# A change to a kernel

A Trainium2 kernel in raw Bass for eight cores. Each change is traced through the code before it is run; then its result is given, and at the end why.

## The inputs

From the reference program:

~~~python
D_MODEL = 1024
BATCH = 4
SEQ = 8192
DEPTH = 2
A_WIDTH = D_MODEL // 2
CONV_WIDTH = 3
B_WIDTH = D_MODEL // 2
POOL_WINDOWS = (2, 4, 8, 16)
B_GROUPS = len(POOL_WINDOWS)
B_GROUP_DIM = B_WIDTH // B_GROUPS
EVEN_IN = 4 * A_WIDTH + 2 * B_WIDTH
EVEN_MIX = A_WIDTH + B_WIDTH
C_WIDTH = D_MODEL
C_HEADS = 8
C_HEAD_DIM = C_WIDTH // C_HEADS
CHUNK = 128
ODD_IN = 3 * C_WIDTH
N_EVEN = (DEPTH + 1) // 2
N_ODD = DEPTH // 2
EPS = 1e-6
def setup_inputs(seed: int = 0) -> dict:
    key = jax.random.key(seed)
    ks = jax.random.split(key, 16)
    f32 = jnp.float32
    nrm = lambda k, shape, s: jax.random.normal(k, shape, f32) * s
    return {
        "x": nrm(ks[0], (BATCH, SEQ, D_MODEL), 1.0),
        "pre_norm": 1.0 + nrm(ks[1], (DEPTH, D_MODEL), 0.05),
        "post_norm": 1.0 + nrm(ks[2], (DEPTH, D_MODEL), 0.05),
        "even_w_in": nrm(ks[3], (N_EVEN, D_MODEL, EVEN_IN), D_MODEL ** -0.5),
        "even_conv_w": nrm(ks[4], (N_EVEN, CONV_WIDTH, A_WIDTH), CONV_WIDTH ** -0.5),
        "even_pool_w": nrm(ks[5], (N_EVEN, B_GROUPS, B_GROUP_DIM, B_GROUP_DIM), B_GROUP_DIM ** -0.5),
        "even_pool_scale": 1.0 + nrm(ks[6], (N_EVEN, B_WIDTH), 0.1),
        "even_w_out": nrm(ks[7], (N_EVEN, EVEN_MIX, D_MODEL), EVEN_MIX ** -0.5),
        "odd_w_in": nrm(ks[8], (N_ODD, D_MODEL, ODD_IN), D_MODEL ** -0.5),
        "odd_ln_g": 1.0 + nrm(ks[9], (N_ODD, C_WIDTH), 0.05),
        "odd_ln_b": nrm(ks[10], (N_ODD, C_WIDTH), 0.02),
        "odd_w_s": nrm(ks[11], (N_ODD, C_HEADS, CHUNK, CHUNK), CHUNK ** -0.5),
        "odd_b_s": 1.0 + nrm(ks[12], (N_ODD, C_HEADS, CHUNK), 0.1),
        "odd_w_out": nrm(ks[13], (N_ODD, C_WIDTH, D_MODEL), C_WIDTH ** -0.5),
    }
~~~

## The kernel

This version passes the check below. Parts that the changes do not touch are left out, as marked.

~~~python
import numpy as np
import concourse.bass as bass
import concourse.mybir as mybir
from concourse.bass_utils import run_bass_kernel_spmd
from contextlib import ExitStack
F32 = mybir.dt.float32
BF16 = mybir.dt.bfloat16
AF = mybir.ActivationFunctionType
ALU = mybir.AluOpType
NCORES = 8
D = 1024
T = 512
NT = 8
NB = 2 * NT
HAL = 16
EPS = 1e-6
NA = 115
NA2 = 256
RING = 6
def layer_of(k):
    return 0 if k < NT else 1
def _order():
    st = [("ldp", -1, 0), ("ldp", 0, 0), ("ldp", 0, 1), ("ldp", 0, 2), ("ldp", 0, 3), ("w0", 0, 0), ("w0", 0, 1),
          ("sq", -1, 0), ("var", -1, 0), ("pre", -1, 0), ("tr", -1, 0), ("w0", 0, 2)]
    for h in range(2):
        for u in (2 * h, 2 * h + 1):
            st += [("sq", 0, u)]
        st += [("var", 0, h), ("w0", 0, 3 + h)]
        for u in (2 * h, 2 * h + 1):
            st += [("pre", 0, u), ("tr", 0, u)]
    for k in range(NB):
        p, n = k - 1, k + 1
        last = n == NB
        def nxt(*kinds):
            return [] if last else [(kind, n, i) for kind, i in kinds]
        def prv(*kinds):
            return [] if p < 0 else [(kind, p, i) for kind, i in kinds]
        def prv0(*kinds):
            return prv(*kinds) if p >= 0 and layer_of(p) == 0 else []
        head = []
        if k >= 2:
# ... lines 42 to 46 left out
        mid1 = prv(("st", 0), ("ldr", 2))
        mid2 = prv(("st", 1), ("ldr", 3))
# ... lines 49 to 52 left out
        if k == 0:
            head = []
            mid1 = []
            mid2 = [("ldp", 1, 0), ("ldp", 1, 1), ("ldp", 1, 2), ("ldp", 1, 3)]
        if k == 1:
            head = [("ldr", 0, 0), ("ldr", 0, 1), ("ldp", 2, 0), ("ldp", 2, 1), ("ldp", 2, 2), ("ldp", 2, 3)]
        def out(u):
            return prv(("out", u), ("pvar", u))
        if layer_of(k) == 0:
            halo = [("A", -1, 0)] if k == 0 else []
            st += head
            if k == 0:
                st += [("plw", 0, 0), ("w0", 0, 5), ("w0", 0, 6)]
            st += halo + [("A", k, 0)] + nxt(("sq", 0), ("sq", 1)) * (k > 0) + prv0(("mix", 3))
            st += ([("B", -1, 0)] if k == 0 else []) + [("B", k, 0)]
            st += prv(("out", 0)) + [("mix", k, 0)] + nxt(("var", 0)) * (k > 0) + prv(("pvar", 0)) + [("conv", k, 0)]
            st += prv(("pst", 0)) + mid1
            if k == 0:
                st += [("w0", 0, 7), ("w0", 0, 8), ("w0", 0, 9)]
            st += ([("A", -1, 1)] if k == 0 else []) + [("A", k, 1)]
            st += (nxt(("pre", 0), ("pre", 1)) if k > 0 else []) + [("conv", k, 1)]
            st += prv(("out", 1), ("pvar", 1)) + (nxt(("sq", 2)) if k > 0 else []) + prv(("pst", 1)) + mid2
            if k == 0:
                st += [("w0", 0, 10), ("w0", 0, 11)]
# ... lines 77 to 95 left out
            st += prv(("out", 3), ("pvar", 3)) + nxt(("tr", 3)) * (k > 0) + [("conv", k, 3)] + prv(("pst", 3))
            st += nxt(("tr", 2), ("tr", 3)) * (k == 0)
            st += ([("B", -1, 3)] if k == 0 else []) + [("B", k, 3)]
            if k == 2:
                st += [("setup1", 2, 0), ("setup2", 2, 0), ("wv", 2, 0)]
            if k == NT - 1:
                st += [("wuz", k, 6), ("wuz", k, 7)]
        else:
            st += head
            st += [("V", k, 0), ("vn", k, 0)] + prv0(("mix", 3)) + nxt(("sq", 0))
            st += [("V", k, 1), ("vn", k, 1)] + nxt(("sq", 1))
            st += [("out", p, 0), ("pvar", p, 0)] + nxt(("var", 0)) + [("pst", p, 0)] + mid1
            if k == NT:
                st += [("wout1", k, 0)]
            st += [("V", k, 2), ("vn", k, 2)] + nxt(("pre", 0))
            st += [("V", k, 3), ("vn", k, 3)] + nxt(("pre", 1))
            st += [("out", p, 1), ("pvar", p, 1), ("pst", p, 1)] + mid2
            st += [("H", k, 0), ("S", k, 0), ("yh", k, 0)] + nxt(("tr", 0), ("sq", 2))
            st += [("S", k, 1), ("H", k, 1), ("yh", k, 1)] + nxt(("tr", 1), ("sq", 3))
            st += [("S", k, 2), ("H", k, 2), ("yh", k, 2)] + nxt(("var", 1))
            st += [("out", p, 2), ("pvar", p, 2)] + nxt(("pre", 2)) + [("pst", p, 2)] + mid3
            st += [("S", k, 3), ("H", k, 3), ("yh", k, 3)] + nxt(("pre", 3))
            st += [("S", k, 4), ("H", k, 4), ("yh", k, 4)] + nxt(("tr", 2))
            st += [("S", k, 5), ("H", k, 5), ("yh", k, 5)] + nxt(("tr", 3))
            st += [("out", p, 3), ("pvar", p, 3), ("pst", p, 3)]
            st += [("S", k, 6), ("H", k, 6), ("yh", k, 6)]
            st += [("S", k, 7), ("H", k, 7), ("yh", k, 7)]
    k = NB - 1
    st += [("st", k - 1, 3), ("ldr", k, 2), ("ldr", k, 3)]
    for u in range(4):
        st += [("out", k, u), ("pvar", k, u), ("pst", k, u), ("st", k, u)]
    return st
ORDER = _order()
def _numbered(kinds):
    return {s: n + 1 for n, s in enumerate(s for s in ORDER if s[0] in kinds)}
def build_nc():
    TOK = NT * T
    nc = bass.Bass("TRN2", target_bir_lowering=False, dynamic_dma_scratch_size=4096)
    dt = nc.dram_tensor
    x_d = dt("x", [TOK, D], F32, kind="ExternalInput").ap()
# ... lines 136 to 149 left out
    with es:
        def sb(name, shape, dtype):
            return es.enter_context(nc.sbuf_tensor(name, shape, dtype))
        def ps(name, shape, dtype):
            return es.enter_context(nc.psum_tensor(name, shape, dtype))
        def sem(name):
            return es.enter_context(nc.semaphore(name))
# ... lines 157 to 176 left out
        vbuf = sb("vbuf", [128, 4, D], BF16)
        tmpo = [sb(f"tmpo{i}", [128, D], F32) for i in range(2)]
        gpo = sb("gpo_sb", [128, 2, D], F32)
# ... lines 180 to 184 left out
        plw = sb("plw_bf", [128, 4, 128], BF16)
        identb = sb("identb", [128, 128], BF16)
        small = sb("small", [128, 288], F32)
        psG = [ps(f"psG{i}", [128, 2 * 512], F32) for i in range(3)]
        psO = ps("psO", [128, D], F32)
# ... lines 190 to 195 left out
        s_wv = sem("wv_in")
        s_wz = [sem(f"wz{h}_in") for h in range(8)]
        s_ones, s_zero, s_rcnt, s_ident, s_masked, s_rows, s_cterm = [
            sem(n) for n in ("ones_done", "zeroed", "rcnt_done", "ident_done", "masked", "rowsums", "cterm_done")]
        p_tr, p_ch, p_mix, p_v, p_sv, p_out = [
            sem(n) for n in ("pe_tr", "pe_chunk", "pe_mix", "pe_v", "pe_sv", "pe_out")]
        a_sq, a_xs, a_xa, a_za, a_xp, a_zp, a_vn, a_zh, a_po = [
            sem(n) for n in ("act_sq", "act_xs", "act_xa", "act_za", "act_xp", "act_zp", "act_vn", "act_zh", "act_po")]
        d_var, d_xs, d_hT, d_halo, d_h, d_g, d_c1, d_c2, d_xh, d_sum, d_pool, d_edge, d_yb, d_bn, d_agg, d_lnv, \
            d_nm, d_sv, d_uz, d_pv, d_to = [
                sem(n) for n in ("dve_var", "dve_xs", "dve_hT", "dve_halo", "dve_h", "dve_g", "dve_c1", "dve_c2",
                                 "dve_xh", "dve_sum", "dve_pool", "dve_edge", "dve_yb", "dve_bn", "dve_agg",
                                 "dve_lnv", "dve_nm", "dve_sv", "dve_uz", "dve_pv", "dve_to")]
        g_r, g_c0, g_ya, g_lr, g_yh, g_pr, g_add = [
            sem(n) for n in ("pool_r", "pool_c0", "pool_ya", "pool_lr", "pool_yh", "pool_pr", "pool_add")]
        block = es.enter_context(nc.Block())
        cwc = lambda j, i: cst[:, 16 + j * 3 + i:17 + j * 3 + i]
        pscl = lambda j: cst[:, 28 + j:29 + j]
        lngc = lambda h: cst[:, 32 + h:33 + h]
        lnbc = lambda h: cst[:, 40 + h:41 + h]
        neghalf = lambda n: cst[:, 112:112 + n]
        rcnt = lambda g: small[:, 224 + g * 16:240 + g * 16]
        identf = cst2[:, 0:128]
# ... lines 219 to 222 left out
        c_ss = lambda k, a, b: col(k, a, b)
        c_r = lambda k, a, b: col(k, 8 + a, 8 + b)
        c_var = lambda k, a, b: col(k, 4 + a, 4 + b)
        c_pss = lambda k, u: col(k, 12 + u, 13 + u)
        c_pv = lambda k, u: col(k, 16 + u, 17 + u)
        c_pr = lambda k, u: col(k, 20 + u, 21 + u)
        c_ln = lambda k, u, a, b: col(k, 24 + u * 20 + a, 24 + u * 20 + b)
        nSq, nVar, nPre, nTr, nA, nB, nV, nH, nS, nOut, nSt = [
            _numbered((kind,)) for kind in ("sq", "var", "pre", "tr", "A", "B", "V", "H", "S", "out", "st")]
        realA = {s: n + 1 for n, s in enumerate(s for s in ORDER if s[0] == "A" and s[1] >= 0)}
        realB = {s: n + 1 for n, s in enumerate(s for s in ORDER if s[0] == "B" and s[1] >= 0)}
        nXs = nSq
        parts = {"A": ("xa", "gc", "za", "gb"), "B": ("xp", "zp"), "mix": ("m",), "V": ("v0", "v1"), "H": ("z", "u"),
                 "S": ("s",), "tr": ("t",), "setup1": ("r0", "r1")}
        units, nCh = [], {}
        for s in ORDER:
            for part in (("ha",) if s[0] == "A" and s[1] < 0 else ("xp",) if s[0] == "B" and s[1] < 0
                         else parts.get(s[0], ())):
                units.append((s, part))
                if s[0] in ("A", "B", "H"):
                    nCh[s, part] = len(nCh) + 1
        number = {q: n for n, q in enumerate(units)}
        def bank(s, part):
            n = number[s, part] % 6
            return psG[n // 2][:, (n % 2) * 512:(n % 2 + 1) * 512]
        uses = [s for s in ORDER if s[0] in ("ldp", "ldr")]
        use = {s: n for n, s in enumerate(uses)}
        row = lambda kind, k, u: ring[use[kind, k, u] % RING]
        loaded = lambda kind, k, u: (s_ld[use[kind, k, u] % RING], 16 * (use[kind, k, u] // RING + 1))
        stored, out_of = {}, [0] * RING
        for s in ORDER:
            if s[0] == "st":
                r = use["ldr", s[1], s[2]] % RING
                out_of[r] += 1
                stored[s] = (s_st[r], 16 * out_of[r])
        def pso(k, u):
            return psO[:, :] if k < NB - 1 or u == 0 else psG[u - 1][:, :]
        @block.sync
        def _(e):
            e.dma_start(out=cst[:, :], in_=cst_d[:, :]).then_inc(s_cst, 16)
            e.dma_start(out=cst2[:, :], in_=cst2_d[:, :]).then_inc(s_id, 16)
            def ring_free(s):
                n = use[s] - RING
                if n < 0:
                    return
                kind, k, u = uses[n]
                if kind == "ldp":
                    e.wait_ge(a_xs, nPre["pre", k, u])
                    e.wait_ge(d_xs, nPre["pre", k, u])
                else:
                    e.wait_ge(*stored["st", k, u])
            for s in ORDER:
                kind, k, u = s
                if kind in ("ldp", "ldr"):
                    ti = max(k, 0) % NT
                    rows = HAL if k < 0 else 128
                    src = xh_d if k < 0 else (x_d if layer_of(k) == 0 else x1_d)[ti * T + u * 128:ti * T + u * 128 + 128, :]
                    ring_free(s)
                    if layer_of(k) == 1:
                        e.wait_ge(*stored["st", k - NT, u])
                    if k == 1 and kind == "ldp" and u == 0:
                        e.wait_ge(s_w0[4], 16)
                    if k == 1 and kind == "ldp" and u == 2:
                        e.wait_ge(s_w0[6], 16)
                    e.dma_start(out=row(kind, k, u)[0:rows, :], in_=src).then_inc(loaded(kind, k, u)[0], 16)
                    if s == ("ldp", 1, 3):
                        e.dma_start(out=gpo[:, :, :], in_=gpo_d.rearrange("p (l d) -> p l d", l=2)).then_inc(s_gpo, 16)
                    if s == ("ldp", 2, 3):
                        e.dma_start(out=wm, in_=wst_d[:, :]).then_inc(s_wst, 16)
                        e.dma_start(out=cterm[:, :, :], in_=bsb_d.rearrange("p (h t) -> p h t", h=8)).then_inc(s_bsb, 16)
                elif kind == "st":
                    ti = k % NT
                    dst = (x1_d if layer_of(k) == 0 else out_d)[ti * T + u * 128:ti * T + u * 128 + 128, :]
                    e.wait_ge(g_add, nOut["out", k, u])
                    e.dma_start(out=dst, in_=row("ldr", k, u)[:, :]).then_inc(stored[s][0], 16)
            for r in range(RING):
                e.wait_ge(s_st[r], 16 * out_of[r])
        @block.tensor
        def _(e):
            def bank_free(s, part):
                n = number[s, part] - 6
                if n >= 0:
                    released(*units[n])
            def released(q, part):
                if part == "ha" or part == "gc":
                    e.wait_ge(d_h, nA[q])
                elif part == "xa":
                    e.wait_ge(a_xa, nA[q])
                elif part == "za":
                    e.wait_ge(a_za, realA[q])
                elif part == "gb":
                    e.wait_ge(d_g, realA[q])
                elif part == "xp":
                    e.wait_ge(a_xp, nB[q])
                elif part == "zp":
                    e.wait_ge(a_zp, realB[q])
                elif part == "m":
                    e.wait_ge(d_yb, realB["B", q[1], q[2]])
                elif part == "v0":
                    e.wait_ge(a_vn, 2 * nV[q] - 1)
                elif part == "v1":
                    e.wait_ge(a_vn, 2 * nV[q])
                elif part == "z":
                    e.wait_ge(a_zh, nH[q])
                elif part == "u":
                    e.wait_ge(d_uz, nH[q])
                elif part == "s":
                    e.wait_ge(d_sv, nS[q])
                elif part == "t":
                    e.wait_ge(d_hT, nTr[q])
                elif part == "r0":
                    e.wait_ge(s_cterm, 4)
                elif part == "r1":
                    e.wait_ge(s_cterm, 8)
            def chunk(slot, dst, rhs):
                for dk in range(8):
                    i = e.matmul(out=dst, lhsT=Win[:, slot, dk, :], rhs=rhs[:, dk, :], start=(dk == 0), stop=(dk == 7))
                return i
            e.wait_ge(s_ident, 1)
            for s in ORDER:
                kind, k, j = s
                if kind == "tr":
                    rows = HAL if k < 0 else 128
                    xi = xs[(nXs["sq", k, j] - 1) % 4]
                    dst = bank(s, "t").bitcast(BF16)
                    e.wait_ge(a_xs, nPre["pre", k, j])
                    e.wait_ge(d_xs, nPre["pre", k, j])
                    bank_free(s, "t")
                    for dk in range(8):
# ... lines 352 to 354 left out
                elif kind in ("A", "B") and k < 0:
                    e.wait_ge(d_hT, nTr["tr", -1, 0])
                    if kind == "A":
                        bank_free(s, "ha")
# ... lines 359 to 365 left out
                elif kind in ("A", "B"):
                    if j == 0 and kind == "A":
                        e.wait_ge(d_hT, nTr["tr", k, 3])
                    for i, part in enumerate(parts[kind]):
                        if k == 0 and i % 2 == 0:
# ... lines 371 to 381 left out
                elif kind == "V":
                    e.wait_ge(d_hT, nTr["tr", k, 3])
                    if nV[s] == 1:
                        e.wait_ge(s_wv, 64)
# ... lines 386 to 405 left out
                elif kind == "setup1":
                    e.wait_ge(s_ones, 1)
                    e.wait_ge(s_masked, 1)
                    for half in range(2):
                        bank_free(s, f"r{half}")
                        e.matmul(out=bank(s, f"r{half}"), lhsT=onesf[:, :], rhs=wm[:, half * 512:(half + 1) * 512],
                                 start=True, stop=True).then_inc(s_rows, 1)
                elif kind == "out":
                    l = layer_of(k)
                    if k == NB - 1 and j > 0:
                        for b in (2 * j - 2, 2 * j - 1):
                            released(*units[max(n for n in range(len(units)) if n % 6 == b)])
                    elif nOut[s] > 1:
                        e.wait_ge(d_to, nOut[s] - 1)
                    if l == 0:
                        e.wait_ge(g_ya, realA["A", k, 3])
                        e.wait_ge(d_yb, realB["B", k, 3])
                    else:
                        e.wait_ge(g_yh, nH["H", k, 7])
                    if k in (0, NT):
                        e.wait_ge(s_wo[l], 64)
                    for eh in range(2):
                        for ck in range(8):
                            i = e.matmul(out=pso(k, j)[:, eh * 512:(eh + 1) * 512],
                                         lhsT=yT[par(k)][:, ck, j * 128:(j + 1) * 128],
                                         rhs=Wout[l][:, ck, eh * 512:(eh + 1) * 512], start=(ck == 0), stop=(ck == 7))
                    i.then_inc(p_out, 1)
        @block.scalar
        def _(e):
            e.wait_ge(s_zero, 1)
            for s in ORDER:
                kind, k, j = s
                if kind == "sq":
                    rows = HAL if k < 0 else 128
                    e.wait_ge(*loaded("ldp", k, j))
                    if nXs[s] > 4:
                        e.wait_ge(p_tr, nXs[s] - 4)
                    e.activation(out=xs[(nXs[s] - 1) % 4][0:rows, :], in_=row("ldp", k, j)[0:rows, :], func=AF.Square,
                                 accum_out=c_ss(k, j, j + 1)[0:rows, :]).then_inc(a_sq, 1)
                elif kind == "pre":
                    rows = HAL if k < 0 else 128
                    e.wait_ge(g_r, nVar["var", k, j // 2])
                    e.activation(out=xs[(nXs["sq", k, j] - 1) % 4][0:rows, 0:512], in_=row("ldp", k, j)[0:rows, 0:512],
                                 func=AF.Copy, scale=c_r(k, j, j + 1)[0:rows, :]).then_inc(a_xs, 1)
                elif kind == "A" and k < 0:
                    e.wait_ge(p_ch, nCh[s, "ha"])
                    if nA[s] > 2:
                        e.wait_ge(d_h, nA[s] - 2)
                    e.activation(out=tmpa[nA[s] % 2][:, 0:2], in_=bank(s, "ha")[:, HAL - 2:HAL],
                                 func=AF.Copy).then_inc(a_xa, 1)
                elif kind == "A":
                    e.wait_ge(p_ch, nCh[s, "xa"])
                    if nA[s] > 2:
                        e.wait_ge(d_h, nA[s] - 2)
                    e.activation(out=tmpa[nA[s] % 2][:, :], in_=bank(s, "xa"), func=AF.Copy).then_inc(a_xa, 1)
                    e.wait_ge(p_ch, nCh[s, "za"])
                    if realA[s] > 2:
                        e.wait_ge(g_ya, realA[s] - 2)
                    e.activation(out=tmps[realA[s] % 2][:, :], in_=bank(s, "za"), func=AF.Silu).then_inc(a_za, 1)
                elif kind == "B" and k < 0:
                    e.wait_ge(p_ch, nCh[s, "xp"])
                    e.activation(out=xpbuf[j][:, 0:HAL], in_=bank(s, "xp")[:, 0:HAL], func=AF.Copy).then_inc(a_xp, 1)
                elif kind == "B":
                    e.wait_ge(p_ch, nCh[s, "xp"])
                    if k > 0:
                        e.wait_ge(d_xh, realB["B", k - 1, j])
                    e.activation(out=xpbuf[j][:, HAL:HAL + T], in_=bank(s, "xp"), func=AF.Copy).then_inc(a_xp, 1)
                    e.wait_ge(p_ch, nCh[s, "zp"])
                    if realB[s] > 2:
                        e.wait_ge(d_yb, realB[s] - 2)
                    e.activation(out=tmpz[realB[s] % 2][:, :], in_=bank(s, "zp"), func=AF.Silu).then_inc(a_zp, 1)
                elif kind == "vn":
                    e.wait_ge(d_nm, nV["V", k, j])
                    if k > NT:
                        e.wait_ge(p_sv, nS["S", k - 1, 7])
# ... lines 481 to 484 left out
                elif kind == "H":
                    e.wait_ge(p_ch, nCh[s, "z"])
                    if nH[s] > 2:
                        e.wait_ge(g_yh, nH[s] - 2)
                    else:
                        e.wait_ge(g_ya, len(realA))
                    e.activation(out=tmph[nH[s] % 2][:, :], in_=bank(s, "z"), func=AF.Silu).then_inc(a_zh, 1)
                elif kind == "out":
                    e.wait_ge(p_out, nOut[s])
                    if nOut[s] > 2:
                        e.wait_ge(g_add, nOut[s] - 2)
                    e.activation(out=tmpo[nOut[s] % 2][:, :], in_=pso(k, j), func=AF.Square,
                                 accum_out=c_pss(k, j)).then_inc(a_po, 1)
        @block.vector
        def _(e):
            nSum = 0
            e.wait_ge(s_cst, 16)
            e.wait_ge(s_zero, 1)
            e.reciprocal(out=small[:, 224:288], in_=cst[:, 48:112]).then_inc(s_rcnt, 1)
            e.wait_ge(s_id, 16)
            e.tensor_copy(out=identb[:, :], in_=identf).then_inc(s_ident, 1)
            for s in ORDER:
                kind, k, j = s
                l = layer_of(k)
                if kind == "var":
                    n = 1 if k < 0 else 2
                    e.wait_ge(a_sq, nSq["sq", k, 2 * j + n - 1])
                    e.tensor_scalar(out=c_var(k, 2 * j, 2 * j + n), in0=c_ss(k, 2 * j, 2 * j + n), scalar1=1.0 / D,
                                    scalar2=EPS, op0=ALU.mult, op1=ALU.add).then_inc(d_var, 1)
                elif kind == "pre":
                    rows = HAL if k < 0 else 128
                    e.wait_ge(g_r, nVar["var", k, j // 2])
                    e.tensor_scalar(out=xs[(nXs["sq", k, j] - 1) % 4][0:rows, 512:1024],
                                    in0=row("ldp", k, j)[0:rows, 512:1024], scalar1=c_r(k, j, j + 1)[0:rows, :],
                                    scalar2=None, op0=ALU.mult).then_inc(d_xs, 1)
                elif kind == "tr":
                    rows = HAL if k < 0 else 128
                    dst = hTh[:, :, :] if k < 0 else hT[par(k)][:, :, j * 128:j * 128 + rows]
                    e.wait_ge(p_tr, nTr[s])
                    src = bank(s, "t").bitcast(BF16)
                    e.tensor_tensor(out=dst, in0=src.rearrange("p (k t) -> p k t", k=8)[:, :, 0:rows],
                                    in1=cst[:, l * 8:(l + 1) * 8].unsqueeze(2).to_broadcast([128, 8, rows]),
                                    op=ALU.mult).then_inc(d_hT, 1)
                elif kind == "A" and k < 0:
                    e.wait_ge(a_xa, nA[s])
                    e.tensor_tensor(out=hbuf[j][:, 0:2], in0=bank(s, "ha")[:, 2 * HAL - 2:2 * HAL],
                                    in1=tmpa[nA[s] % 2][:, 0:2], op=ALU.mult).then_inc(d_h, 1)
                elif kind == "A":
                    b = realA[s] % 2
# ... lines 534 to 539 left out
                    e.tensor_tensor(out=hbuf[j][:, 2:2 + T], in0=bank(s, "gc"), in1=tmpa[nA[s] % 2][:, :],
                                    op=ALU.mult).then_inc(d_h, 1)
                    e.wait_ge(a_za, realA[s])
                    e.wait_ge(p_ch, nCh[s, "gb"])
                    e.tensor_tensor(out=tmps[b][:, :], in0=bank(s, "gb"), in1=tmps[b][:, :],
                                    op=ALU.mult).then_inc(d_g, 1)
                elif kind == "conv":
                    a = ("A", k, j)
# ... lines 548 to 550 left out
                    e.scalar_tensor_tensor(out=tmpc[b][:, :], in0=hbuf[j][:, 1:1 + T], scalar=cwc(j, 1),
                                           in1=tmpc[b][:, :], op0=ALU.mult, op1=ALU.add).then_inc(d_c1, 1)
                    e.wait_ge(d_c1, realA[a])
                    e.scalar_tensor_tensor(out=tmpc[b][:, :], in0=hbuf[j][:, 2:2 + T], scalar=cwc(j, 2),
                                           in1=tmpc[b][:, :], op0=ALU.mult, op1=ALU.add).then_inc(d_c2, 1)
                    e.tensor_copy(out=hbuf[j][:, 0:2], in_=hbuf[j][:, T:T + 2]).then_inc(d_halo, 1)
                elif kind == "B" and k >= 0:
# ... lines 558 to 564 left out
                    while ws < w:
# ... lines 566 to 569 left out
                        e.tensor_tensor(out=dst[:, lo:hi], in0=src[:, lo:hi], in1=src[:, lo - ws:hi - ws],
                                        op=ALU.add).then_inc(d_sum, 1)
                        nSum += 1
                        src, ws, n = dst, 2 * ws, n + 1
# ... lines 574 to 579 left out
                    if k == 0:
                        t16 = edge[:, j * HAL:(j + 1) * HAL]
                        e.wait_ge(s_rcnt, 1)
                        e.tensor_tensor(out=t16, in0=src[:, HAL:2 * HAL], in1=rcnt(j), op=ALU.mult).then_inc(d_edge, 1)
                        e.wait_ge(d_edge, 2 * j + 1)
                        e.wait_ge(d_pool, realB[s])
# ... lines 586 to 588 left out
                elif kind == "mix":
# ... lines 590 to 592 left out
                    if k >= 2:
                        e.wait_ge(p_out, nOut["out", k - 2, 3])
                    e.scalar_tensor_tensor(out=yT[par(k)][:, 4 + j, :], in0=bank(s, "m"), scalar=pscl(j),
                                           in1=tmpz[n % 2][:, :], op0=ALU.mult, op1=ALU.mult).then_inc(d_yb, 1)
                elif kind == "V":
                    for eh in range(2):
# ... lines 599 to 603 left out
                    e.tensor_scalar(out=c_ln(k, j, 14, 15), in0=c_ln(k, j, 13, 14), scalar1=1.0, scalar2=EPS,
                                    op0=ALU.mult, op1=ALU.add).then_inc(d_lnv, 1)
                elif kind == "vn":
                    e.wait_ge(g_lr, nV["V", k, j])
                    e.scalar_tensor_tensor(out=c_ln(k, j, 16, 17), in0=c_ln(k, j, 12, 13), scalar=-1.0,
                                           in1=c_ln(k, j, 15, 16), op0=ALU.mult, op1=ALU.mult).then_inc(d_nm, 1)
                elif kind == "H":
                    b = nH[s] % 2
                    e.wait_ge(p_ch, nCh[s, "u"])
                    e.wait_ge(a_zh, nH[s])
                    e.tensor_tensor(out=tmph[b][:, :], in0=bank(s, "u"), in1=tmph[b][:, :],
                                    op=ALU.mult).then_inc(d_uz, 1)
                elif kind == "S":
                    b = nS[s] % 2
# ... lines 618 to 622 left out
                    e.scalar_tensor_tensor(out=tmpv[b][:, :].rearrange("p (c t) -> p c t", c=4),
                                           in0=bank(s, "s").rearrange("p (c t) -> p c t", c=4), scalar=lngc(j),
                                           in1=cterm[:, j, :].unsqueeze(1).to_broadcast([128, 4, 128]), op0=ALU.mult,
                                           op1=ALU.add).then_inc(d_sv, 1)
                elif kind == "mask":
                    wmh = wm.rearrange("p (h t) -> p h t", h=8)
                    e.wait_ge(s_wst, 16)
                    e.tensor_tensor(out=wmh, in0=wmh, in1=maskv.unsqueeze(1).to_broadcast([128, 8, 128]),
                                    op=ALU.mult).then_inc(s_masked, 1)
                    e.wait_ge(s_masked, 1)
                    e.tensor_copy(out=wsT[:, :, :], in_=wmh).then_inc(s_masked, 1)
                elif kind == "setup2":
                    e.wait_ge(s_bsb, 16)
                    for h in range(8):
                        e.wait_ge(s_rows, 1 + h // 4)
                        rs = bank(("setup1", 2, 0), f"r{h // 4}")
                        e.scalar_tensor_tensor(out=cterm[:, h, :], in0=rs[:, (h % 4) * 128:(h % 4 + 1) * 128],
                                               scalar=lnbc(h), in1=cterm[:, h, :], op0=ALU.mult,
                                               op1=ALU.add).then_inc(s_cterm, 1)
                elif kind == "pvar":
                    n = nOut["out", k, j]
                    e.wait_ge(a_po, n)
                    e.tensor_scalar(out=c_pv(k, j), in0=c_pss(k, j), scalar1=1.0 / D, scalar2=EPS, op0=ALU.mult,
                                    op1=ALU.add).then_inc(d_pv, 1)
                elif kind == "pst":
                    n = nOut["out", k, j]
                    e.wait_ge(g_pr, n)
                    if n == 1:
                        e.wait_ge(s_gpo, 16)
                    e.scalar_tensor_tensor(out=tmpo[n % 2][:, :], in0=pso(k, j), scalar=c_pr(k, j), in1=gpo[:, l, :],
                                           op0=ALU.mult, op1=ALU.mult).then_inc(d_to, 1)
        @block.gpsimd
        def _(e):
            e.memset(ap=small[:, 0:224], constant=0.0).then_inc(s_zero, 1)
            for s in ORDER:
                kind, k, j = s
                if kind == "w0":
                    e.dma_start(out=Win[:, 2 * j:2 * j + 2, :, :], in_=win0_d[2 * j:2 * j + 2, :, :, :].rearrange(
                        "s p k n -> p s k n")).then_inc(s_w0[j], 16)
                elif kind == "plw":
                    e.dma_start(out=plw[:, :, :], in_=plw_d[:, :, :]).then_inc(s_plw, 16)
                    e.memset(ap=onesf[:, :], constant=1.0).then_inc(s_ones, 1)
                elif kind == "var":
                    if k < 0:
                        e.wait_ge(s_cst, 16)
                    n = 1 if k < 0 else 2
                    e.wait_ge(d_var, nVar[s])
                    e.tensor_tensor(out=c_r(k, 2 * j, 2 * j + n), in0=c_var(k, 2 * j, 2 * j + n), in1=neghalf(n),
                                    op=ALU.pow).then_inc(g_r, 1)
                elif kind == "A" and k >= 0:
                    b = realA[s] % 2
                    e.wait_ge(d_h, nA[s])
                    if realA[s] > 2:
                        e.wait_ge(g_ya, realA[s] - 2)
                    e.tensor_scalar(out=tmpc[b][:, :], in0=hbuf[j][:, 0:T], scalar1=cwc(j, 0), scalar2=0.0,
                                    op0=ALU.mult, op1=ALU.add).then_inc(g_c0, 1)
                elif kind == "conv":
                    n = realA["A", k, j]
                    e.wait_ge(d_c2, n)
                    e.wait_ge(d_g, n)
                    if k >= 2:
                        e.wait_ge(p_out, nOut["out", k - 2, 3])
                    e.tensor_tensor(out=yT[par(k)][:, j, :], in0=tmpc[n % 2][:, :], in1=tmps[n % 2][:, :],
                                    op=ALU.mult).then_inc(g_ya, 1)
                elif kind == "V":
                    e.wait_ge(d_lnv, nV[s])
                    e.tensor_tensor(out=c_ln(k, j, 15, 16), in0=c_ln(k, j, 14, 15), in1=neghalf(1),
                                    op=ALU.pow).then_inc(g_lr, 1)
                elif kind == "yh":
                    n = nH["H", k, j]
                    e.wait_ge(d_sv, n)
                    e.wait_ge(d_uz, n)
                    e.wait_ge(p_out, nOut["out", k - 2, 3])
                    e.tensor_tensor(out=yT[par(k)][:, j, :], in0=tmpv[n % 2][:, :], in1=tmph[n % 2][:, :],
                                    op=ALU.mult).then_inc(g_yh, 1)
                elif kind == "pvar":
                    n = nOut["out", k, j]
                    e.wait_ge(d_pv, n)
                    e.tensor_tensor(out=c_pr(k, j), in0=c_pv(k, j), in1=neghalf(1), op=ALU.pow).then_inc(g_pr, 1)
                elif kind == "pst":
                    n = nOut["out", k, j]
                    x_in = row("ldr", k, j)
                    e.wait_ge(*loaded("ldr", k, j))
                    e.wait_ge(d_to, n)
                    e.tensor_tensor(out=x_in[:, :], in0=x_in[:, :], in1=tmpo[n % 2][:, :], op=ALU.add).then_inc(g_add, 1)
                elif kind == "wout0":
                    for q in range(4):
                        e.dma_start(out=Wout0[:, 2 * q:2 * q + 2, :],
                                    in_=wout_d[0][q * 256:(q + 1) * 256, :].rearrange(
# ... lines 712 to 724 left out
                elif kind == "wout1":
                    e.wait_ge(p_ch, nCh[("B", NT - 1, 3), "zp"])
                    for q in range(4):
                        e.dma_start(out=Wout[1][:, 2 * q:2 * q + 2, :],
# ... lines 729 to 745 left out
def _host_consts2():
    c = np.zeros((128, NA2), np.float32)
    c[:, 0:128] = np.eye(128, dtype=np.float32)
    s = np.arange(128)
    c[:, 128:256] = (s[:, None] <= s[None, :]).astype(np.float32)
    return c
def _chunks(w, order):
    c = w.reshape(8, 128, w.shape[1] // 128, 128).transpose(2, 1, 0, 3)
    return np.ascontiguousarray(c[order])
_NC_CACHE = {}
def kernel(**inputs):
# ... lines 757 to 761 left out
    TOK = NT * T
    gpo = np.ascontiguousarray(np.broadcast_to(a["post_norm"].reshape(1, 2 * D), (128, 2 * D)))
    bsb = np.ascontiguousarray(np.broadcast_to(a["odd_b_s"][0].reshape(1, D), (128, D)))
    wst = np.ascontiguousarray(a["odd_w_s"][0].transpose(2, 0, 1).reshape(128, D))
    plw = np.ascontiguousarray(a["even_pool_w"][0].transpose(1, 0, 2))
# ... lines 767 to 771 left out
        lo = c * TOK
# ... lines 773 to 790 left out
~~~

## The check

Each version is built for the chip and then run in the instruction-level simulator with its race detector on. The run must end, and the outputs must be finite and agree with the reference within bounds. A version can fail by a data race, a semaphore race, a deadlock, NaN or inf, wrong values, a read of memory that it has not written, or a refusal by the build. The simulator fills memory that was never written with NaN and refuses most reads of bytes that still belong to an earlier tile.

## Change 1, to the kernel above

~~~diff
--- before.py
+++ after.py
@@ -20,14 +20,14 @@
 def layer_of(k):
     return 0 if k < NT else 1
 def _order():
-    st = [("ldp", -1, 0), ("ldp", 0, 0), ("ldp", 0, 1), ("ldp", 0, 2), ("ldp", 0, 3), ("w0", 0, 0), ("w0", 0, 1),
-          ("sq", -1, 0), ("var", -1, 0), ("pre", -1, 0), ("tr", -1, 0), ("w0", 0, 2)]
-    for h in range(2):
-        for u in (2 * h, 2 * h + 1):
-            st += [("sq", 0, u)]
-        st += [("var", 0, h), ("w0", 0, 3 + h)]
-        for u in (2 * h, 2 * h + 1):
-            st += [("pre", 0, u), ("tr", 0, u)]
+    st = [("ldp", -1, 0), ("ldp", 0, 0), ("ldp", 0, 1), ("ldp", 0, 2), ("ldp", 0, 3), ("w0", 0, 0),
+          ("sq", -1, 0), ("var", -1, 0), ("pre", -1, 0), ("tr", -1, 0)]
+    for u in range(4):
+        st += [("sq", 0, u), ("var", 0, u)]
+        if u > 0:
+            st += [("tr", 0, u - 1)]
+        st += [("pre", 0, u)]
+    st += [("plw", 0, 0), ("w0", 0, 1), ("w0", 0, 2), ("tr", 0, 3), ("w0", 0, 3), ("w0", 0, 4)]
     for k in range(NB):
         p, n = k - 1, k + 1
         last = n == NB
@@ -62,7 +62,7 @@
             halo = [("A", -1, 0)] if k == 0 else []
             st += head
             if k == 0:
-                st += [("plw", 0, 0), ("w0", 0, 5), ("w0", 0, 6)]
+                st += [("w0", 0, 5), ("w0", 0, 6)]
             st += halo + [("A", k, 0)] + nxt(("sq", 0), ("sq", 1)) * (k > 0) + prv0(("mix", 3))
             st += ([("B", -1, 0)] if k == 0 else []) + [("B", k, 0)]
             st += prv(("out", 0)) + [("mix", k, 0)] + nxt(("var", 0)) * (k > 0) + prv(("pvar", 0)) + [("conv", k, 0)]
@@ -102,28 +102,28 @@
                 st += [("wuz", k, 6), ("wuz", k, 7)]
         else:
             st += head
-            st += [("V", k, 0), ("vn", k, 0)] + prv0(("mix", 3)) + nxt(("sq", 0))
-            st += [("V", k, 1), ("vn", k, 1)] + nxt(("sq", 1))
+            st += [("V", k, 0), ("vn", k, 0)] + nxt(("sq", 0))
+            st += [("V", k, 1), ("vn", k, 1)] + prv0(("mix", 3)) + nxt(("sq", 1))
             st += [("out", p, 0), ("pvar", p, 0)] + nxt(("var", 0)) + [("pst", p, 0)] + mid1
-            if k == NT:
-                st += [("wout1", k, 0)]
             st += [("V", k, 2), ("vn", k, 2)] + nxt(("pre", 0))
             st += [("V", k, 3), ("vn", k, 3)] + nxt(("pre", 1))
             st += [("out", p, 1), ("pvar", p, 1), ("pst", p, 1)] + mid2
             st += [("H", k, 0), ("S", k, 0), ("yh", k, 0)] + nxt(("tr", 0), ("sq", 2))
             st += [("S", k, 1), ("H", k, 1), ("yh", k, 1)] + nxt(("tr", 1), ("sq", 3))
             st += [("S", k, 2), ("H", k, 2), ("yh", k, 2)] + nxt(("var", 1))
+            if k == NT:
+                st += [("wout1", k, 0)]
             st += [("out", p, 2), ("pvar", p, 2)] + nxt(("pre", 2)) + [("pst", p, 2)] + mid3
             st += [("S", k, 3), ("H", k, 3), ("yh", k, 3)] + nxt(("pre", 3))
             st += [("S", k, 4), ("H", k, 4), ("yh", k, 4)] + nxt(("tr", 2))
             st += [("S", k, 5), ("H", k, 5), ("yh", k, 5)] + nxt(("tr", 3))
-            st += [("out", p, 3), ("pvar", p, 3), ("pst", p, 3)]
+            st += [("out", p, 3), ("pvar", p, 3), ("pst", p, 3)] * (not last)
             st += [("S", k, 6), ("H", k, 6), ("yh", k, 6)]
             st += [("S", k, 7), ("H", k, 7), ("yh", k, 7)]
     k = NB - 1
-    st += [("st", k - 1, 3), ("ldr", k, 2), ("ldr", k, 3)]
+    st += [("out", k - 1, 3), ("pvar", k - 1, 3), ("pst", k - 1, 3), ("st", k - 1, 3), ("ldr", k, 2), ("ldr", k, 3)]
     for u in range(4):
-        st += [("out", k, u), ("pvar", k, u), ("pst", k, u), ("st", k, u)]
+        st += [("out", k, u), ("pg", k, u), ("pvar", k, u), ("pst", k, u), ("st", k, u)]
     return st
 ORDER = _order()
 def _numbered(kinds):
@@ -202,10 +202,10 @@
         a_sq, a_xs, a_xa, a_za, a_xp, a_zp, a_vn, a_zh, a_po = [
             sem(n) for n in ("act_sq", "act_xs", "act_xa", "act_za", "act_xp", "act_zp", "act_vn", "act_zh", "act_po")]
         d_var, d_xs, d_hT, d_halo, d_h, d_g, d_c1, d_c2, d_xh, d_sum, d_pool, d_edge, d_yb, d_bn, d_agg, d_lnv, \
-            d_nm, d_sv, d_uz, d_pv, d_to = [
+            d_nm, d_sv, d_uz, d_pv, d_to, d_pg = [
                 sem(n) for n in ("dve_var", "dve_xs", "dve_hT", "dve_halo", "dve_h", "dve_g", "dve_c1", "dve_c2",
                                  "dve_xh", "dve_sum", "dve_pool", "dve_edge", "dve_yb", "dve_bn", "dve_agg",
-                                 "dve_lnv", "dve_nm", "dve_sv", "dve_uz", "dve_pv", "dve_to")]
+                                 "dve_lnv", "dve_nm", "dve_sv", "dve_uz", "dve_pv", "dve_to", "dve_pg")]
         g_r, g_c0, g_ya, g_lr, g_yh, g_pr, g_add = [
             sem(n) for n in ("pool_r", "pool_c0", "pool_ya", "pool_lr", "pool_yh", "pool_pr", "pool_add")]
         block = es.enter_context(nc.Block())
@@ -232,6 +232,8 @@
         realA = {s: n + 1 for n, s in enumerate(s for s in ORDER if s[0] == "A" and s[1] >= 0)}
         realB = {s: n + 1 for n, s in enumerate(s for s in ORDER if s[0] == "B" and s[1] >= 0)}
         nXs = nSq
+        vcols = lambda k, j: (0, 1) if k < 0 else (j, j + 1) if k == 0 else (2 * j, 2 * j + 2)
+        var_of = lambda k, u: ("var", k, u if k == 0 else u // 2)
         parts = {"A": ("xa", "gc", "za", "gb"), "B": ("xp", "zp"), "mix": ("m",), "V": ("v0", "v1"), "H": ("z", "u"),
                  "S": ("s",), "tr": ("t",), "setup1": ("r0", "r1")}
         units, nCh = [], {}
@@ -256,7 +258,7 @@
                 out_of[r] += 1
                 stored[s] = (s_st[r], 16 * out_of[r])
         def pso(k, u):
-            return psO[:, :] if k < NB - 1 or u == 0 else psG[u - 1][:, :]
+            return psO[:, :] if k < NB - 1 or u == 3 else psG[u][:, :]
         @block.sync
         def _(e):
             e.dma_start(out=cst[:, :], in_=cst_d[:, :]).then_inc(s_cst, 16)
@@ -293,7 +295,10 @@
                 elif kind == "st":
                     ti = k % NT
                     dst = (x1_d if layer_of(k) == 0 else out_d)[ti * T + u * 128:ti * T + u * 128 + 128, :]
-                    e.wait_ge(g_add, nOut["out", k, u])
+                    if k < NB - 1:
+                        e.wait_ge(g_add, nOut["out", k, u])
+                    else:
+                        e.wait_ge(d_to, nOut["out", k, u])
                     e.dma_start(out=dst, in_=row("ldr", k, u)[:, :]).then_inc(stored[s][0], 16)
             for r in range(RING):
                 e.wait_ge(s_st[r], 16 * out_of[r])
@@ -412,11 +417,11 @@
                                  start=True, stop=True).then_inc(s_rows, 1)
                 elif kind == "out":
                     l = layer_of(k)
-                    if k == NB - 1 and j > 0:
-                        for b in (2 * j - 2, 2 * j - 1):
+                    if k == NB - 1 and j < 3:
+                        for b in (2 * j, 2 * j + 1):
                             released(*units[max(n for n in range(len(units)) if n % 6 == b)])
                     elif nOut[s] > 1:
-                        e.wait_ge(d_to, nOut[s] - 1)
+                        e.wait_ge(d_to, nOut["out", NB - 2, 3] if k == NB - 1 else nOut[s] - 1)
                     if l == 0:
                         e.wait_ge(g_ya, realA["A", k, 3])
                         e.wait_ge(d_yb, realB["B", k, 3])
@@ -444,7 +449,7 @@
                                  accum_out=c_ss(k, j, j + 1)[0:rows, :]).then_inc(a_sq, 1)
                 elif kind == "pre":
                     rows = HAL if k < 0 else 128
-                    e.wait_ge(g_r, nVar["var", k, j // 2])
+                    e.wait_ge(g_r, nVar[var_of(k, j)])
                     e.activation(out=xs[(nXs["sq", k, j] - 1) % 4][0:rows, 0:512], in_=row("ldp", k, j)[0:rows, 0:512],
                                  func=AF.Copy, scale=c_r(k, j, j + 1)[0:rows, :]).then_inc(a_xs, 1)
                 elif kind == "A" and k < 0:
@@ -491,6 +496,10 @@
                     e.activation(out=tmph[nH[s] % 2][:, :], in_=bank(s, "z"), func=AF.Silu).then_inc(a_zh, 1)
                 elif kind == "out":
                     e.wait_ge(p_out, nOut[s])
+                    if k == NB - 1:
+                        e.activation(out=vbuf[:, j, :], in_=pso(k, j), func=AF.Square,
+                                     accum_out=c_pss(k, j)).then_inc(a_po, 1)
+                        continue
                     if nOut[s] > 2:
                         e.wait_ge(g_add, nOut[s] - 2)
                     e.activation(out=tmpo[nOut[s] % 2][:, :], in_=pso(k, j), func=AF.Square,
@@ -507,13 +516,13 @@
                 kind, k, j = s
                 l = layer_of(k)
                 if kind == "var":
-                    n = 1 if k < 0 else 2
-                    e.wait_ge(a_sq, nSq["sq", k, 2 * j + n - 1])
-                    e.tensor_scalar(out=c_var(k, 2 * j, 2 * j + n), in0=c_ss(k, 2 * j, 2 * j + n), scalar1=1.0 / D,
-                                    scalar2=EPS, op0=ALU.mult, op1=ALU.add).then_inc(d_var, 1)
+                    lo, hi = vcols(k, j)
+                    e.wait_ge(a_sq, nSq["sq", k, hi - 1])
+                    e.tensor_scalar(out=c_var(k, lo, hi), in0=c_ss(k, lo, hi), scalar1=1.0 / D, scalar2=EPS, op0=ALU.mult,
+                                    op1=ALU.add).then_inc(d_var, 1)
                 elif kind == "pre":
                     rows = HAL if k < 0 else 128
-                    e.wait_ge(g_r, nVar["var", k, j // 2])
+                    e.wait_ge(g_r, nVar[var_of(k, j)])
                     e.tensor_scalar(out=xs[(nXs["sq", k, j] - 1) % 4][0:rows, 512:1024],
                                     in0=row("ldp", k, j)[0:rows, 512:1024], scalar1=c_r(k, j, j + 1)[0:rows, :],
                                     scalar2=None, op0=ALU.mult).then_inc(d_xs, 1)
@@ -644,6 +653,23 @@
                     e.wait_ge(a_po, n)
                     e.tensor_scalar(out=c_pv(k, j), in0=c_pss(k, j), scalar1=1.0 / D, scalar2=EPS, op0=ALU.mult,
                                     op1=ALU.add).then_inc(d_pv, 1)
+                elif kind == "pg":
+                    n = nOut["out", k, j]
+                    e.wait_ge(p_out, n)
+                    if j < 2:
+                        e.wait_ge(g_add, n - 2)
+                    else:
+                        e.wait_ge(d_to, n - 2)
+                    e.tensor_tensor(out=tmpo[n % 2][:, :], in0=pso(k, j), in1=gpo[:, l, :],
+                                    op=ALU.mult).then_inc(d_pg, 1)
+                elif kind == "pst" and k == NB - 1:
+                    n = nOut["out", k, j]
+                    x_in = row("ldr", k, j)
+                    e.wait_ge(*loaded("ldr", k, j))
+                    e.wait_ge(d_pg, j + 1)
+                    e.wait_ge(g_pr, n)
+                    e.scalar_tensor_tensor(out=x_in[:, :], in0=tmpo[n % 2][:, :], scalar=c_pr(k, j), in1=x_in[:, :],
+                                           op0=ALU.mult, op1=ALU.add).then_inc(d_to, 1)
                 elif kind == "pst":
                     n = nOut["out", k, j]
                     e.wait_ge(g_pr, n)
@@ -657,6 +683,10 @@
             for s in ORDER:
                 kind, k, j = s
                 if kind == "w0":
+                    if j == 1:
+                        e.wait_ge(*loaded("ldp", 0, 2))
+                    if j == 2:
+                        e.wait_ge(*loaded("ldp", 0, 3))
                     e.dma_start(out=Win[:, 2 * j:2 * j + 2, :, :], in_=win0_d[2 * j:2 * j + 2, :, :, :].rearrange(
                         "s p k n -> p s k n")).then_inc(s_w0[j], 16)
                 elif kind == "plw":
@@ -665,9 +695,9 @@
                 elif kind == "var":
                     if k < 0:
                         e.wait_ge(s_cst, 16)
-                    n = 1 if k < 0 else 2
+                    lo, hi = vcols(k, j)
                     e.wait_ge(d_var, nVar[s])
-                    e.tensor_tensor(out=c_r(k, 2 * j, 2 * j + n), in0=c_var(k, 2 * j, 2 * j + n), in1=neghalf(n),
+                    e.tensor_tensor(out=c_r(k, lo, hi), in0=c_var(k, lo, hi), in1=neghalf(hi - lo),
                                     op=ALU.pow).then_inc(g_r, 1)
                 elif kind == "A" and k >= 0:
                     b = realA[s] % 2
@@ -699,7 +729,7 @@
                     n = nOut["out", k, j]
                     e.wait_ge(d_pv, n)
                     e.tensor_tensor(out=c_pr(k, j), in0=c_pv(k, j), in1=neghalf(1), op=ALU.pow).then_inc(g_pr, 1)
-                elif kind == "pst":
+                elif kind == "pst" and k < NB - 1:
                     n = nOut["out", k, j]
                     x_in = row("ldr", k, j)
                     e.wait_ge(*loaded("ldr", k, j))
~~~

### Trace

1. The hunks in diff order.
 - `_order` prologue: one `var` per row tile for k=0, `tr` shifted by one, `plw` and `w0` 1 to 4 moved after the norm work.
 - Layer 0, k=0: `plw` is dropped from its old place.
 - Layer 1: `mix(7,3)` moves behind `V(8,1)`, `wout1` moves behind `yh(8,2)`, `out(14,3)` moves to the tail, and a new kind `pg` appears.
 - Semaphore `d_pg` is added, with `vcols` and `var_of`.
 - `pso`: the last block puts u=0..2 in `psG[u]` and u=3 in `psO`.
 - Sync: the last stores wait on `d_to`. PE: the bank waits of the last outs are re-indexed.
 - Scalar: `pre` uses `var_of`; the last Squares write `vbuf`.
 - Vector: `var` and `pre` are re-indexed; `pg` and a last-block `pst` are new.
 - Pool: waits before `w0` 1 and 2, `var` re-indexed, `pst` only for k < 15.

2. Prologue counts. `nVar` runs (-1,0)=1, (0,0)=2, (0,1)=3, (0,2)=4, (0,3)=5, then (1,0)=6. `vcols(0,2)` is (2,3); `vcols(1,1)` is (2,4); `vcols(-1,0)` is (0,1). `var_of(-1,0)` gives ("var",-1,0), `var_of(0,3)` gives ("var",0,3), and `var_of(1,3)` gives ("var",1,1). Every key exists. Vector writes `c_var(0,2,3)` after `a_sq >= 4`, Pool turns it into `c_r(0,2,3)` with `neghalf(1)`, and `g_r >= 4` gates both halves of `pre(0,2)`. The chain is complete.

3. Does the interleaving lock up? Scalar runs sq0, pre0, sq1, pre1 and so on; Vector runs var0, pre0, var1, tr0, pre1. `tr0` on Vector needs `p_tr >= 2`, which needs only pre0 from both engines. `sq(0,3)` is number 5 in `xs[0]` and waits `p_tr >= 1` from `tr(-1,0)`. Nothing waits on a later item.

4. Pool queue. `w0` 1 waits `loaded("ldp",0,2)`: use 3, `s_ld[3] >= 16`; `w0` 2 waits use 4. Both loads go out with no ring wait. Could a later load on slot 3 also meet the first wait? The next use of slot 3 is use 9, `ldr(0,0)`. Sync issues it after `ldp(1,0)`, which has waited `e.wait_ge(s_w0[4], 16)`, and Pool issues `w0` 4 after both new waits. The increments cannot mix. All twelve `w0` indices still appear once. The target of `onesf` is declared in left-out lines; its memset still follows the last prologue `var` on Pool, whose input needs `sq(0,3)`, as before.

5. `mix(7,3)` after `V(8,1)`. Unit numbers and banks are recomputed from `ORDER`. The V units' predecessors at distance 6 are earlier in every queue, and V(8,0) is released by `a_vn`, which does not depend on the mix. `out(7,0)` still follows and waits `d_yb >= 32`. Between B(7,3) and the mix, the printed Vector work writes `c_ln` only. The mix lines on PE are left out, but their semaphore is counted in order. No cycle shows.

6. `wout1` later. Its wait on `p_ch` for B(7,3) `zp` travels with it. `Wout[1]` is first read by `out(8,0)` in block 9, under `e.wait_ge(s_wo[l], 64)`. The move only delays the load.

7. Tail numbering. `nOut` is 60 for (14,3) and 61 to 64 for block 15. `out(14,3)` waits `d_to >= 59` and reads `yT[par(14)]`; block 15's `yh` writes the other parity. `out(15,0)` goes to banks 0 and 1, `out(15,1)` to 2 and 3, `out(15,2)` to 4 and 5, each after `released` on the last unit of the bank. `out(15,3)` goes to `psO` after `d_to >= 60`, that is after `pst(14,3)` read it. The waits match the new mapping.

8. `vbuf` as Square output. Can block 15's S matmuls still be reading it? Scalar waits `p_out >= 61`, and the Trainium skill states that matmuls start and complete in program order, so S(15,7) has finished. The size [128, 1024] matches, and the output is in SBUF, so the PSUM write-dtype rule does not apply. This closes.

9. `tmpo` reuse. `pg` n=61 takes `tmpo[1]` after `g_add >= 59`; n=62 takes `tmpo[0]` after `g_add >= 60`; n=63 waits `d_to >= 61`; n=64 waits `d_to >= 62`. Pool's `g_add` stops at 60, exactly what is asked. `d_pg` is 1..4 and `pst` waits `j + 1`. The product out·gpo is scaled by `c_pr`, then x is added: the same formula. `pst` waits for its `ldr`, and sync stores after `d_to`. `pg` has one PSUM input and one SBUF input, which is legal. `s_gpo` was awaited at n=1 on this engine.

10. Who reads `pso(15,0)`, and when? Scalar: `e.wait_ge(p_out, nOut[s])`, then Square with `in_=pso(k, j)`. Vector: `pg` has `e.wait_ge(p_out, n)` and `in0=pso(k, j)`. Is there any order between the two? In the old `pst`, Vector waited `g_pr`, which follows `d_pv`, which follows `a_po`, so the Square had finished. In `pg`, `a_po` is awaited only afterwards, by `pvar`. The `g_add` and `d_to` waits in `pg` concern n-2, not this Square.

11. So at p_out = 61 both engines are released on banks 0 and 1, all 128 partitions, 1024 columns each. The same holds at 62, 63 and 64 unless an engine lags. The Trainium skill's PSUM page says a ScalarE read together with a VectorE read of one bank and quadrant raises `PSUM_COLLISION`, reads against reads included, and that the colliding readers mostly get wrong data.

12. Does any printed path already overlap such reads? The `ha` and `xa` reads by Scalar are of another bank, or are ordered by `a_xa`; the V banks are read by Scalar only after `d_nm`; `out` was ordered through `g_pr`. `pg` is the first unordered pair. Both accesses only read, so a detector of plain read and write hazards would see nothing there.

13. Weighing. Counts, banks, buffer reuse and queue order hold on the printed lines. The one fault found is the pair of unordered reads of one PSUM bank by Scalar and Vector in the last block, four times, released by the same semaphore. The forecast is a PSUM bank conflict first met at `pg(15,0)`. The doubt is whether the check counts two reads; if not, the version should pass.

Verdict before the run: it fails with a data race (chance of passing: 48 in 100).

### Result

The version failed with a data race.

~~~text
PsumBankConflict: PSUM bank conflict (core 0): DVE READ(psG0) and the earlier Activation READ(psG0) both use PSUM bank 0, partitions 0-31, and nothing orders them: the earlier instruction is Activation instruction #455 and engine DVE is only synchronized with Activation instructions through #454.
Prior Instruction I-7818 : ACT Activation out=[dt.bfloat16@vbuf_set:[[4096, 128], [1, 1024]], dt.float32@small_set+124:[[288, 128], [1, 1]]] in=[dt.float32@psG0_set:[[1024, 128], [1, 1024]], 0, 1, 0] func=ActivationFunctionType.Square  update:S[act_po]++1
Current Instruction I-10093 : DVE TensorTensor out=[dt.float32@tmpo1_set:[[1024, 128], [1, 1024]]] in=[dt.float32@psG0_set:[[1024, 128], [1, 1024]], dt.float32@gpo_sb_set+1024:[[2048, 128], [1, 1024]]] op=AluOpType.mult  update:S[dve_pg]++1
~~~

## Trying a fix

Step 10 found it. I-7818, Activation #455, is the Square of `psG0`; I-10093 is `pg(15,0)`, with DVE synchronized only through #454. `pg` must follow `a_po >= n`; placing it behind `pvar`, which already waits for that count, leaves it free to overlap Pool's power.

~~~diff
--- before.py
+++ after.py
@@ -124,5 +124,5 @@
     st += [("out", k - 1, 3), ("pvar", k - 1, 3), ("pst", k - 1, 3), ("st", k - 1, 3), ("ldr", k, 2), ("ldr", k, 3)]
     for u in range(4):
-        st += [("out", k, u), ("pg", k, u), ("pvar", k, u), ("pst", k, u), ("st", k, u)]
+        st += [("out", k, u), ("pvar", k, u), ("pg", k, u), ("pst", k, u), ("st", k, u)]
     return st
 ORDER = _order()
~~~

Vector now waits for `a_po` 61 to 64 in `pvar` before the matching `pg`, so all four pairs of reads are ordered. The Square waits only for `p_out`, and Pool's power only for `d_pv`, so no cycle arises. Bank numbers, `nOut` and the `d_pg` counts stay the same. The remaining risk is a second fault behind the first, in the `vbuf` reuse or the last stores; their printed waits hold. Chance of passing: 90 in 100.

The patched version passed the check.

The run confirms that no unordered pair of bank accesses is left for the check to report, and that the `vbuf` reuse and the last stores, named as risks, pass it; the patched version was not run on a chip. The patch cures the fault. It gives up the overlap of `pg` with the Square of the same output, while the change's split of the last multiply stays.

## Why change 1 failed

The rule is on the PSUM page of the Trainium skill: two engines that access one bank and quadrant at the same time conflict even when both only read. In the passing kernel "pst" read `pso(k, j)` after `g_pr`, which followed `d_pv` and `a_po`, so the Square had finished. A chip can be harmed when the reads overlap: the page's measurements have colliding readers mostly getting wrong data.

The trace in hindsight. The verdict before the run was right, and for the right cause. Step 10 decided it, by setting "pg"'s `p_out` wait beside the Square's and noting that `a_po` is awaited only later in "pvar"; step 11 supplied the read-against-read rule. Both hold.

The result settles the doubt of steps 12 and 13: the checker does count two reads of one bank. Steps 4 and 5 touch left-out lines (the declaration behind `onesf`, the PE mix code) and say so. No second fault was named, and none showed: the patched version keeps all the other moves that the trace cleared and passes.

To carry over. When a change moves a PSUM read on one engine ahead of a wait that used to follow another engine's read of the same bank, check that a completion wait still orders the two reads; waiting on the matmul alone does not.
